# A change to a kernel

A Trainium2 kernel in raw Bass. Each change is traced through the code before it is run; then its result is given, and at the end why.

## The inputs

From the reference program:

~~~python
D_MODEL = 1024
BATCH = 1
SEQ = 512
DEPTH = 1
GRID_W = 64
CTX_LEN = 256
MLA_HEADS = 8
QK_NOPE = 64
QK_ROPE = 32
QK_DIM = QK_NOPE + QK_ROPE
V_DIM = 64
Q_LORA = 384
KV_LORA = 256
ROPE_THETA = 10000.0
Q_BLOCK = 128
F_GROUPS = 4
F_GROUP_DIM = 128
D_F = F_GROUPS * F_GROUP_DIM
OFF_Q = 0
OFF_KV = OFF_Q + Q_LORA
OFF_KPE = OFF_KV + KV_LORA
OFF_F = OFF_KPE + QK_ROPE
OFF_GA = OFF_F + D_F
OFF_GB = OFF_GA + D_MODEL
N_IN = OFF_GB + D_MODEL
N_EXPERTS = 16
D_EXPERT = 512
CAPACITY_FACTOR = 2
EPS = 1e-6
LRU_HEADS = 16
LRU_HEAD_DIM = 64
D_LRU = LRU_HEADS * LRU_HEAD_DIM
SC_GROUPS = 8
SC_GROUP_DIM = 64
D_SC = SC_GROUPS * SC_GROUP_DIM
D_MIX = D_LRU + D_SC
D_IN = 2 * D_LRU + 3 * D_SC
LRU_CONV_WIDTH = 4
SC_CONV_WIDTH = 3
RG_C = 8.0
D_FF = 3 * D_MODEL
FFN_CONV_WIDTH = 3
_drawn_inputs = setup_inputs
def setup_inputs(seed=0):
    out = dict(first_inputs(seed))
    for name, value in second_inputs(seed + 1).items():
        if name != "x":
            out[name + "_2"] = value
    return out
def setup_inputs(seed=0):
    import zlib
    import numpy as np
    out = dict(_drawn_inputs(seed))
    spreads = {}
    factors = {'ctx': 5.746,
     'c_ctx': 4.001,
     'b_mod': 3.425,
     'norm1_g': 8.0,
     'q_a_norm_g': 8.0,
     'kv_a_norm_g': 8.0,
     'w_q_up': 3.367,
     'q_norm_g': 8.0,
     'k_norm_g': 8.0,
     'norm2_g': 7.982,
     'norm1_g_2': 3.651,
     'lru_ba_2': 64.0,
     'lru_bx_2': 64.0,
     'norm2_g_2': 22.408,
     'final_g_2': 7.484,
     'lru_conv_b_2': 8.0}
    for name, (base, spread) in spreads.items():
        noise = np.random.default_rng([zlib.crc32(name.encode()), seed]).standard_normal(out[name].shape)
        drawn = base * np.exp(spread * noise) if base else spread * noise
        out[name] = __import__('jax').numpy.asarray(drawn.astype(out[name].dtype))
    for name, factor in factors.items():
        out[name] = (out[name] * factor).astype(out[name].dtype)
    return out
~~~

## The kernel

This version passes the check below. Parts that the changes do not touch are left out, as marked.

~~~python
import concourse.bass as bass
from concourse import mybir
from contextlib import ExitStack
F32 = mybir.dt.float32
F32R = mybir.dt.float32r
I32 = mybir.dt.int32
U32 = mybir.dt.uint32
ALU = mybir.AluOpType
ACT = mybir.ActivationFunctionType
AX = mybir.AxisListType
P = 128
T = 512
# ... lines 13 to 25 left out
TT = T // P
KT = TK // P
NE = 16
CAP = 2 * T // NE
FE = 512 // P
PAIRS = NE // 2
# ... lines 32 to 48 left out
FH = T // 2
HH = H // 2
# ... lines 51 to 60 left out
COLS = {}
# ... lines 62 to 71 left out
        self.at = {}
    def add(self, *name):
        assert name not in self.at, name
        self.at[name] = len(self.at)
# ... lines 76 to 79 left out
class Plan:
    def __init__(self):
        self.tiles = Order()
        self.bank, self.freed, self.prev = [], [], []
# ... lines 84 to 92 left out
    def add(self, *name, by="dve", raw=(), split=(), bank=None):
        t = len(self.tiles)
        self.tiles.add(*name)
        b = self.banks[(t - self.start) % self.nb] if bank is None else bank
        self.bank.append(b)
        if isinstance(by, str):
            self.counts[by] += 1
            by = (by, self.counts[by])
        self.freed.append(by)
        self.prev.append(self.owner.get(b))
        self.owner[b] = t
        for c in raw:
            self.last_user["raw", c] = t
        for c in split:
            self.last_user["split", c] = t
    def freed_count(self, t):
        return self.freed[t][1]
# ... lines 110 to 119 left out
    def add(split):
        nonlocal ns, nr
        out.append((split, ns if split else nr))
        ns, nr = ns + split, nr + (not split)
# ... lines 124 to 148 left out
def split_steps():
# ... lines 150 to 176 left out
    for i in range(PAIRS):
# ... lines 178 to 192 left out
RES2 = 2 * KD + PAIRS * KD
# ... lines 194 to 201 left out
SQ0 = 5 + QL + KL + 1
X_TOK = [(t, half) for t in range(TT) for half in range(2)]
Y_TILES = [(t, half) for t in range(TT) for half in range(2)]
# ... lines 205 to 211 stand in the diff
    p.add("ssqx_rows", by="act", bank=6)
    p.add("ssq_x", by=("rcol_done", 1), bank=5)
    for g in range(4):
# ... lines 215 to 219 left out
    p.add("ssq_cc", by=("rcol_done", 2), bank=7)
# ... lines 221 to 230 left out
    p.add("ssq_c", by=("rcol_done", 3))
# ... lines 232 to 259 left out
    def four_o(j, bank=None):
# ... lines 261 to 313 left out
    def combine(i, js, banks):
        if i >= 0:
            for j, b in zip(js, banks):
                p.add("combine", i, j, by=("resid_done", 2 * KD + i * KD + j + 1), bank=b)
    p.add("ids", 0, by=("ids_done", 1), bank=5)
    p.add("ids", 1, by=("ids_done", 2), bank=6)
# ... lines 320 to 331 stand in the diff
        combine(i - 1, BEHIND_UP, (6, 7))
        p.add("act_t", i, by=("act_t_done", i + 1), bank=2)
        if i + 1 < PAIRS:
            p.add("xe", i + 1, 1, by="act", bank=6)
        combine(i - 1, BEHIND_ACT, (5,))
        for half in range(2):
            p.add("ye", i, half, by=("lo_done", SPLITS["ye", i, half] + 1), bank=3 + half)
        if i + 3 < PAIRS:
            p.add("ids", i + 3, by=("ids_done", i + 4), bank=7)
    for j in range(KD):
        p.add("combine", PAIRS - 1, j, by=("resid_done", RES2 - KD + j + 1), bank=(7, 6, 0, 1, 2, 5, 0, 1)[j])
    w = SPLIT0["w_in_2"]
    def lru_gates(i):
        p.add("lru_r", i, by="act", bank=R_BANKS[i])
        p.add("lru_i", i, by=("lru_b_done", i + 1), bank=I_BANKS[i])
# ... lines 347 to 374 left out
PLAN = make_plan()
TILE = PLAN.tiles
LAST = PLAN.last_user
# ... lines 378 to 393 left out
def build(nc, stream, cols_d, x_d, ctx_d, router_d, wab_d, rope_d, rope_t_d, rot_d, dftc_d, ident_d, iota_d, xt_d, out):
    with ExitStack() as ctx:
        base = 16512
        def at(name, kb, shape, dt=F32):
            return nc.alloc_sbuf_tensor_at(name, shape, dt, offset=base + int(kb * 1024))
        def sem(name):
            return ctx.enter_context(nc.semaphore(name))
# ... lines 401 to 404 left out
        R = 80
# ... lines 406 to 420 left out
        mx2, mxq, gcol = part(112, 8), part(120, 4), part(128, 8)
# ... lines 422 to 493 left out
        sq_acc = at("sq_acc", R + 52, [P, T])
        sq_acc2 = at("sq_acc2", R + 56, [P, T])
        sq_acc3 = at("sq_acc3", R + 88, [P, T])
# ... lines 497 to 503 stand in the diff
        xe = at("xe", R + 56, [P, 2, KD, P])
        ex_last = at("ex_last", R + 64, [P, CH])
        ye_hi = at("ye_hi", R + 72, [P, 2, D], F32R)
        ye_lo = at("ye_lo", R + 80, [P, 2, D], F32R)
        place = at("place", R + 88, [P, 2, T], F32R)
        act_e = at("act_e", R + 92, [P, 2, FE * P])
        ones_row = at("ones_row", R + 112, [NE, T])
# ... lines 511 to 517 stand in the diff
        tri = at("tri", R + 92, [P, P], F32R)
# ... lines 519 to 529 stand in the diff
        b_hi = at("b_hi", R + 16, [P, KD, T], F32R)
        b_lo = at("b_lo", R + 32, [P, KD, T], F32R)
        conv_u = at("conv_u", R + 84, [P, 3, T])
# ... lines 533 to 554 left out
        psum = nc.alloc_psum_tensor("psum", [P, 8, T], F32)
        first_pre = psum[:, PLAN.bank[TILE["rows", 0]], :]
        raw_full = [sem(f"raw_full{i}") for i in range(NRAW)]
# ... lines 558 to 563 stand in the diff
        w_hi_first = sem("w_hi_first")
        w_lo_first = sem("w_lo_first")
        w_lo_half = sem("w_lo_half")
        tile_full = sem("tile_full")
        freed_act = sem("freed_act")
        freed_dve = sem("freed_dve")
# ... lines 570 to 606 left out
        rcol_done = sem("rcol_done")
        bc_full = sem("bc_full")
        xt_in = sem("xt_in")
        ids_done = sem("ids_done")
# ... lines 611 to 627 left out
        lru_b_done = sem("lru_b_done")
# ... lines 629 to 646 left out
        gl_done = sem("gl_done")
        ffz_done = sem("ffz_done")
        freeing = {"act": freed_act, "dve": freed_dve, "lo_done": lo_done, "resid_done": resid_done,
                   "four_done": four_done, "ids_done": ids_done, "kr_done": kr_done, "qtok_done": qtok_done, "ktok_done": ktok_done, "logit_max": logit_max, "rows_copied": rows_copied, "act_done": act_done, "conv_done": conv_done,
                   "pre_done": pre_done, "accg_done": accg_done, "accu_done": accu_done,
                   "modb_done": modb_done, "silu_e": silu_e, "act_t_done": act_t_done,
                   "rcol_done": rcol_done, "lru_b_done": lru_b_done}
        block = ctx.enter_context(nc.Block())
        def col(name, j=0, n=1):
            return cols[:, COLS[name] + j:COLS[name] + j + n]
        def bank(*name):
            return psum[:, PLAN.bank[TILE[name]], :]
        def full(eng, *name):
            eng.wait_ge(tile_full, TILE[name] + 1)
        @block.sync
        def _(sp):
            sp.dma_start(cols[:], cols_d).then_inc(cols_in, 16)
            def load(n, slot):
                sp.dma_start(raw[:, slot, :], stream[n, :, :]).then_inc(raw_full[slot], 16)
# ... lines 666 to 668 left out
            def load_mod(i):
                sp.dma_start(mod_in[i][:], stream[len(CHUNKS) + PAIRS * EX_CHUNKS + i, :, :]
# ... lines 671 to 708 left out
            for t, half in X_TOK:
                w = slice(half * T, half * T + T)
                sp.wait_ge(freed_act, PLAN.freed_count(TILE["x_tok", t, half]))
# ... lines 712 to 733 left out
        def _(pool):
# ... lines 735 to 744 left out
            def lo(c, slot, raw_slot):
                pool.wait_ge(w_hi_done, c + 1)
                if LAST_SPLIT <= c < LAST_SPLIT + NHL:
                    pool.wait_ge(ex_used, last_in(4 + NHL + slot) + 1)
                if c == LAST_SPLIT + 1:
                    pool.wait_ge(lo_done, SPLITS["g", KD - 1] + 1)
                    w = slice(0, CH // 2)
                    nc.gpsimd.tensor_tensor(w_lo[:, slot, w], raw[:, raw_slot, w], w_hi[:, slot, w].bitcast(F32),
                                            ALU.subtract).then_inc(w_lo_half, 1)
                    w = slice(CH // 2, CH)
                    nc.gpsimd.tensor_tensor(w_lo[:, slot, w], raw[:, raw_slot, w], w_hi[:, slot, w].bitcast(F32),
                                            ALU.subtract).then_inc(w_lo_done, 1)
                    return
                nc.gpsimd.tensor_tensor(w_lo[:, slot, :], raw[:, raw_slot, :], w_hi[:, slot, :].bitcast(F32),
                                        ALU.subtract).then_inc(w_lo_done, 1)
            def gather_tokens():
                pool.wait_ge(xt_in, 16 * len(X_TOK))
                for i in range(PAIRS):
                    pool.wait_ge(ids_done, i + 1)
                    if i >= 4:
                        pool.wait_ge(tile_full, TILE["xe", i - 4, 1] + 1)
                    nc.gpsimd.indirect_dma_start(
                        out=xg[:, i % 4, :], out_offset=None, in_=xt_d,
                        in_offset=bass.IndirectOffsetOnAxis(ap=ids[:, i:i + 1], axis=0)).then_inc(gathered[i % 4], 16)
            def add_probs(h):
# ... lines 770 to 772 left out
                for k in range(1, KT if h < H - 1 else KT - 1):
                    pool.wait_ge(freed_act, PLAN.freed_count(TILE["sT", h, k]))
# ... lines 775 to 786 left out
        def _(pe):
            mm = nc.tensor.matmul
            seen = [0]
            def open_tile(*name):
                t = TILE[name]
                prev = PLAN.prev[t]
                if prev is not None:
                    pe.wait_ge(freeing[PLAN.freed[prev][0]], PLAN.freed_count(prev))
# ... lines 795 to 813 left out
            def done(ins):
                ins.then_inc(tile_full, 1)
# ... lines 816 to 827 left out
            def mod_tile(g):
                o = open_tile("mod", g)
                pe.wait_ge(freed_act, PLAN.freed_count(TILE["rows", g]))
# ... lines 831 to 856 left out
            def wait_rcol():
                rcols[0] += 1
                pe.wait_ge(rcol_done, rcols[0])
            def row_sums(o, src, j):
                return mm(o[32 * (j % 4):32 * (j % 4) + 32, :], ones[:, 0:32], src[:, j, :], start=j < 4, stop=j >= 4)
            def sum_columns(name, rows_name, src, tiles):
                o = open_tile(name)
                pe.wait_ge(freed_act, PLAN.freed_count(TILE[rows_name]))
# ... lines 865 to 953 left out
            pe.wait_ge(freed_dve, PLAN.freed_count(TILE["kpe", 1]))
# ... lines 955 to 957 left out
            for g in range(NF + 1):
                if g < NF:
                    pe.wait_ge(lo_done, SPLITS["f", g] + 1)
                    for half in range(2):
                        o = open_tile("f_ch", g, half)
                        for t in range(2):
                            tok = slice((2 * half + t) * P, (2 * half + t + 1) * P)
# ... lines 965 to 967 left out
                if g == 1:
                    o = open_tile("kr")
                    pe.wait_ge(freed_dve, PLAN.freed_count(TILE["rot_k"]))
# ... lines 971 to 984 left out
            for half in range(2):
                for t in range(TT):
                    o = open_tile("uq", half, t)
                    tok = slice(t * P, t * P + P)
# ... lines 989 to 1011 left out
            def token_rows(o, t, off):
                tok = slice(t * P, t * P + P)
# ... lines 1014 to 1061 left out
            def pv_pair(h, k):
                if k == 0 and h >= 2:
                    pe.wait_ge(o_sum, h - 1)
                pe.wait_ge(freed_act, PLAN.freed_count(TILE["sT", h, k + 1]))
# ... lines 1066 to 1080 left out
            for h in range(H):
                b = h % 2
                for k in range(KT):
                    o = open_tile("sT", h, k)
                    if k == 0:
                        pe.wait_ge(lo_done, SPLITS["k", h, 1] + 1)
                        pe.wait_ge(freed_act, PLAN.freed_count(TILE["mx_row", h]))
                    tok = slice(k * P, k * P + P)
# ... lines 1089 to 1113 left out
            def last_columns(norm, buf, slots):
                pe.wait_ge(sq_done, SQ0 + (norm + 1) * KD)
                columns(psum[:, 7, :], 0, buf[:, (KD - 2) % slots, :], TT, start=False).then_inc(cols_done, 1)
# ... lines 1117 to 1134 left out
            def logit_rows(b):
                pe.wait_ge(resid_done, KD + 4 * b + 4)
                for i in range(4):
                    last = mm(lgr[32 * i:32 * i + 32, :], router_g[:, 4 * b + i, :], x1[:, 4 * b + i, :],
# ... lines 1139 to 1156 left out
            for t in range(TT):
                last = mm(o[:, t * NE:(t + 1) * NE], lg_sb[:, t * P:(t + 1) * P], col("sel", 0, NE), start=True, stop=True)
# ... lines 1159 to 1163 left out
            for t in range(TT):
                last = nc.tensor.transpose(o[0:NE, t * P:(t + 1) * P], aff[:, t, :], ident[:])
# ... lines 1166 to 1171 left out
            for t in range(TT):
                last = nc.tensor.transpose(o[:, t * NE:(t + 1) * NE], work[:, t * P:(t + 1) * P], ident[0:NE, 0:NE])
            done(last)
            pe.wait_ge(freed_act, PLAN.freed_count(TILE["x_tok", TT - 1, 1]))
# ... lines 1176 to 1178 left out
            pe.wait_ge(freed_dve, PLAN.freed_count(TILE["work_t"]))
            mm(o[:, 0:TT * NE], tri[:], chosen_t[:].rearrange("p t e -> p (t e)"), start=True, stop=False)
            for t in range(1, TT):
                last = mm(o[:, t * NE:TT * NE].rearrange("p (t e) -> p t e", e=NE), ones_r[:],
                          chosen_t[:, t - 1:t, :].to_broadcast([P, TT - t, NE]), start=False, stop=t == TT - 1)
# ... lines 1184 to 1192 stand in the diff
                pe.wait_ge(gathered[i % 4], 16 * (i // 4 + 1))
                for k in range(4):
                    last = nc.tensor.transpose(o[:, k * P:(k + 1) * P], xg[:, i % 4, (4 * u + k) * P:(4 * u + k + 1) * P],
                                               ident[:])
                done(last)
            def gate_values(i):
# ... lines 1199 to 1206 stand in the diff
                pe.wait_ge(pair_done, i + 1)
                done(mm(o, pair_r[:, i % 2, :], slots_r[:], start=True, stop=True))
            def combine(i, j, first=False):
                o = open_tile("combine", i, j)
                if j % 4 == 0:
                    pe.wait_ge(lo_done, SPLITS["ye", i, j // 4] + 1)
                ch = slice(j * P, j * P + P)
                ins = mm(o, ye_hi[:, i % 2, ch], place[:, i % 2, :], start=True, stop=False)
                if first:
                    ins.then_inc(ex_used, 1)
                done(mm(o, ye_lo[:, i % 2, ch], place[:, i % 2, :], start=False, stop=True))
# ... lines 1218 to 1220 left out
            def two_blocks(o, x_of, m, k0, ks):
                w = expert_chunk(m)
                for k in (k0, k0 + 1):
                    for e in range(2):
                        last = mm(o[e * CAP:(e + 1) * CAP, :], x_of(k, e), w[:, (2 * (k - k0) + e) * T:(2 * (k - k0) + e + 1) * T],
                                  start=k == 0, stop=k == ks - 1)
# ... lines 1227 to 1232 stand in the diff
            token_ids(1)
            idle_products(16, 0)
            for u in range(2):
                dispatch(0, u)
            token_ids(2)
            for i in range(PAIRS):
                m0 = i * EX_CHUNKS
                def combined(js):
                    if i >= 1:
# ... lines 1242 to 1247 stand in the diff
                for c in range(4):
                    if c % 2 == 0:
                        pe.wait_ge(freed_act, PLAN.freed_count(TILE["xe", i, c // 2]))
# ... lines 1251 to 1259 stand in the diff
                    if c == 3:
                        done(last)
                if i + 1 < PAIRS:
                    dispatch(i + 1, 0)
                combined(BEHIND_UP)
# ... lines 1265 to 1269 left out
                if i + 1 < PAIRS:
                    dispatch(i + 1, 1)
                combined(BEHIND_ACT)
# ... lines 1273 to 1278 left out
                if i + 3 < PAIRS:
                    token_ids(i + 3)
            for j in range(6):
                combine(PAIRS - 1, j, first=j == 0)
            w2 = SPLIT0["w_in_2"]
            def gates(j):
                o_r, o_i = open_tile("lru_r", j), open_tile("lru_i", j)
                pe.wait_ge(conv_done, j + 1)
                for s in range(2):
                    a, b = slice(s * HD, s * HD + HD), slice((1 - s) * HD, (1 - s) * HD + HD)
                    last_r = mm(o_r[a, :], wab[a, 0, j, :], conv_u[a, j % 3, :], start=True, stop=True)
                    if s == 1:
                        done(last_r)
                    last_i = mm(o_i[b, :], wab[a, 1, j, :], conv_u[a, j % 3, :], start=True, stop=True)
# ... lines 1293 to 1295 left out
            def sums_behind(k):
                if k < 2:
                    combine(PAIRS - 1, 6 + k)
# ... lines 1299 to 1335 left out
            def bank_free(q, t):
                t -= 5
                if t < 0 and isinstance(q, int) and q == 0:
                    prev = PLAN.prev[FFN0 + t + 5]
                    pe.wait_ge(freeing[PLAN.freed[prev][0]], PLAN.freed_count(prev))
# ... lines 1341 to 1346 left out
            def quarter(q, behind=lambda t: None, last_half=None):
# ... lines 1348 to 1358 left out
                for t in range(2, FFN_TILES):
# ... lines 1360 to 1372 left out
                    if t == FFN_TILES - 1 and last_half is not None:
                        for s in range(2):
                            if s == 0:
                                bank_free(q, t)
                            for k in range(FQ):
                                tok = slice(s * FH, s * FH + FH)
# ... lines 1379 to 1405 left out
            def token_tile(n):
# ... lines 1407 to 1417 left out
                for k in range(4):
                    w, tok, j = slice(k * P, (k + 1) * P), slice(t * P, (t + 1) * P), half * 4 + k
# ... lines 1420 to 1424 left out
            def half_columns(s):
                tok = slice(s * FH, s * FH + FH)
# ... lines 1427 to 1429 left out
                columns(o, 0, sq_last[:, (KD - 2) % 4, tok], 2, start=False).then_inc(cols_done, 1)
# ... lines 1431 to 1446 left out
        def _(act):
            A = nc.scalar.activation
# ... lines 1449 to 1460 left out
            def take(*name):
                split_weights(TILE[name])
                full(act, *name)
                return bank(*name)
# ... lines 1465 to 1474 left out
            A(cpad[:, :, 0:2], col("cond", 0, 16).rearrange("p (k c) -> p k c", c=2), ACT.Silu).then_inc(silu_done, 1)
# ... lines 1476 to 1614 left out
            def residual_squares(names, buf, base, slots=2, part=None, acc=None):
                for j in range(KD):
# ... lines 1617 to 1619 left out
                    if part is not None:
                        hi(b_hi[:, j, :], x1[:, j, :], scale=col(part, j))
# ... lines 1622 to 1625 left out
                    else:
                        if j > slots:
                            act.wait_ge(sq_added, added[0] + j - slots)
                        dst = buf[:, (j - 1) % slots, :]
# ... lines 1630 to 1637 left out
            A(aff[:], aff[:], ACT.Exp).then_inc(aff_exp, 1)
# ... lines 1639 to 1644 left out
            def dispatched(i, u):
                o = take("xe", i, u)
                for j in range(4):
                    k = 4 * u + j
                    ins = A(xe[:, i % 2, k, :], o[:, j * P:(j + 1) * P], ACT.Identity, bias=mod[:, 3 * KD + k, 0:1],
                            scale=a2[:, k:k + 1])
                ins.then_inc(freed_act, 1)
# ... lines 1652 to 1654 left out
            for i in range(PAIRS):
                full(act, "gate_e", i)
                if i == 0:
                    act.wait_ge(slots_done, 1)
                if i >= 1:
                    act.wait_ge(act_done, i)
                A(gate_s[:], bank("gate_e", i), ACT.Silu).then_inc(silu_e, 1)
# ... lines 1662 to 1668 stand in the diff
                    hi(ye_hi[:, i % 2, half * T:half * T + T], bank("ye", i, half), scale=gcol[:, i:i + 1])
            act.dma_start(wab[:], wab_d).then_inc(wab_in, 16)
            def next_part(j):
                act.wait_ge(resid_done, RES2 - KD + j + 1)
                hi(b_hi[:, j, :], x1[:, j, :], scale=col("norm1_g_2", j))
# ... lines 1674 to 1676 left out
            split_weights(TILE["combine", PAIRS - 1, 1])
# ... lines 1678 to 1684 left out
            split_weights(TILE["combine", PAIRS - 1, KD - 1] + 1)
            act.wait_ge(group_summed, 2)
            A(sum_rows[:], psum[:, 6, :], ACT.Copy).then_inc(rows_copied, 1)
            def lru_gates(j):
                A(lru_a[:, j, :], take("lru_r", j), ACT.Sigmoid, bias=col("lru_ba_2", j)).then_inc(freed_act, 1)
                o = take("lru_i", j)
                for s in range(2):
                    a, b = slice(s * HD, s * HD + HD), slice((1 - s) * HD, (1 - s) * HD + HD)
                    ins = A(lru_b[a, j, :], o[b, :], ACT.Sigmoid, bias=cols[a, COLS["lru_bx_2"] + j:COLS["lru_bx_2"] + j + 1])
                ins.then_inc(lru_i_done, 1)
                act.wait_ge(freed_act, PLAN.freed_count(TILE["lru_r", j]))
# ... lines 1696 to 1757 left out
            for j in range(KD - 1):
# ... lines 1759 to 1762 left out
                A(x_gain[:, j, :], x1[:, j, :], ACT.Copy, scale=col("final_g_2", j)).then_inc(x_gain_done, 1)
            def last_square(s):
                tok = slice(s * FH, s * FH + FH)
# ... lines 1766 to 1768 left out
                A(sq_last[:, (KD - 2) % 4, tok], x1[:, KD - 1, tok], ACT.Square).then_inc(sq_done, 1)
# ... lines 1770 to 1773 left out
            def first_half(t):
                act.wait_ge(rcol_done, 7 + t // 2)
# ... lines 1776 to 1786 left out
        def _(dve):
            V = nc.vector
            n = [0]
            def link(ins):
                n[0] += 1
                ins.then_inc(dve_seq, 1)
                dve.wait_ge(dve_seq, n[0])
            def pre_(ins):
                ins.then_inc(pre_done, 1)
# ... lines 1796 to 1798 left out
            def take(*name):
                full(dve, *name)
                return bank(*name)
            def free(ins):
                ins.then_inc(freed_dve, 1)
            V.memset(eps, EPS).then_inc(z_done, 1)
            def mod_evac(g):
# ... lines 1806 to 1810 left out
                dve.wait_ge(freed_dve, PLAN.freed_count(TILE["mod", g]))
# ... lines 1812 to 1815 left out
            def modulation_b(c):
# ... lines 1817 to 1825 left out
                for k in range(1, KD):
                    ins = V.scalar_tensor_tensor(out=acc if k < KD - 1 else macc[:, c % 4, :, :], in0=w[:, :, k, :],
# ... lines 1828 to 1830 left out
                ins.then_inc(macc_done, 1)
            def inverse_norms(src, n, groups):
# ... lines 1833 to 1835 left out
                newton(v_, t, y, rcol[:, 0:n]).then_inc(rcol_done, 1)
# ... lines 1837 to 1912 left out
            dve.wait_ge(freed_dve, PLAN.freed_count(TILE["kpe", 1]))
            def evac_lo(dst, hi_part, *name):
                o = take(*name)
                dve.wait_ge(hi_done, SPLITS[name] + 1)
                V.tensor_tensor(dst, o, hi_part.bitcast(F32), ALU.subtract).then_inc(lo_done, 1)
# ... lines 1918 to 1935 left out
            for g in range(NF + 1):
                if g < NF:
                    for half in range(2):
                        o = take("f_ch", g, half)
                        dve.wait_ge(hi_done, SPLITS["f_ch", g, half] + 1)
                        V.tensor_tensor(fc_lo[:, g % 2, half, :, :], o.rearrange("p (t c) -> p t c", t=2),
                                        fc_hi[:, g % 2, half, :, :].bitcast(F32), ALU.subtract).then_inc(lo_done, 1)
                if g >= 1:
                    dve.wait_ge(freed_act, PLAN.freed_count(TILE["four_s", g - 1]))
# ... lines 1945 to 1947 left out
                    V.tensor_tensor(y[:, T - 1:FH:-1], o[:, 1:FH], s[:, 1:FH], ALU.subtract).then_inc(four_done, 1)
# ... lines 1949 to 1954 left out
            def q_sums(half):
                v_ = bank("uq", half, 0)[:, QW:QW + TT * HH]
                for t in range(TT):
# ... lines 1958 to 1961 left out
                    ins = V.tensor_reduce(v_[:, t * HH:(t + 1) * HH], sqs_q[:, n % 2, :].rearrange("p (h d) -> p h d", h=HH),
                                          AX.X, ALU.add)
                    ins.then_inc(qsum_done, 1)
# ... lines 1965 to 1968 left out
            def q_rows(half):
                if half == 1:
                    full(dve, "uq", 1, TT - 1)
                for t in range(TT):
# ... lines 1973 to 1979 left out
                    for f in range(2):
                        ins = V.tensor_tensor(q_sw[:, :, :, f, :], o_sw[:, :, :, 1 - f, :],
# ... lines 1982 to 2000 left out
            def four_gate(j):
                o = take("four_o", j)
                dve.wait_ge(freed_act, PLAN.freed_count(TILE["gb", j]))
# ... lines 2004 to 2021 left out
            for t in range(KT):
# ... lines 2023 to 2025 left out
                V.tensor_tensor(k_tok[t][:, :, NOPE:QK], kr_tok[:, t, :].unsqueeze(1).to_broadcast([P, H, ROPE]),
                                r.to_broadcast([P, H, ROPE]), ALU.mult).then_inc(ktok_done, 1)
            full(dve, "v", KT - 1)
            V.memset(q_lo[1][QK:QK + 1, :].bitcast(F32), 0.0).then_inc(v_done, 1)
            def head_lo(h):
                b = h % 2
                for name, dst, hi_, tile, w, g in ((("q", h), q_lo[b], q_hi[b], ("qT", h), slice(0, T), "q_gain"),
# ... lines 2033 to 2035 left out
                    V.scalar_tensor_tensor(out=dst[0:QK, w], in0=bank(*tile)[0:QK, 0:w.stop - w.start],
                                           scalar=cols[0:QK, COLS[g]:COLS[g] + 1], in1=hi_[0:QK, w].bitcast(F32),
                                           op0=ALU.mult, op1=ALU.subtract).then_inc(lo_done, 1)
            def maxima(h, behind=None):
# ... lines 2040 to 2045 left out
                dve.wait_ge(freed_dve, PLAN.freed_count(TILE["mx", h, TT - 1, 1]))
                V.tensor_reduce(mxq, mx2.rearrange("p (q s) -> p q s", s=2), AX.X, ALU.max).then_inc(mx_done, 1)
# ... lines 2048 to 2052 left out
            def pair_output(j):
                dve.wait_ge(freed_act, PLAN.freed_count(TILE["sums", j]))
# ... lines 2055 to 2082 left out
            V.tensor_tensor(router_g[:, :, 0:NE], router[:], a2.unsqueeze(2).to_broadcast([P, KD, NE]), ALU.mult).then_inc(router_g_done, 1)
            for j in range(KD + 1):
                if j < KD:
# ... lines 2086 to 2089 left out
                    dve.wait_ge(freed_dve, PLAN.freed_count(TILE["attn_o", j]))
# ... lines 2091 to 2093 left out
            def residual(j, name, base, scale=None):
                o = take(*name)
                if scale is None:
                    ins = V.tensor_tensor(x1[:, j, :], o, x1[:, j, :], ALU.add)
                else:
                    ins = V.scalar_tensor_tensor(out=x1[:, j, :], in0=o, scalar=scale, in1=x1[:, j, :],
                                                 op0=ALU.mult, op1=ALU.add)
                ins.then_inc(resid_done, 1)
            nrms, added = [0], [0]
            def add_square(norm, j, acc, buf, slots):
# ... lines 2104 to 2106 left out
                V.tensor_tensor(acc[:], acc[:], buf[:, (j - 1) % slots, :], ALU.add).then_inc(sq_added, 1)
# ... lines 2108 to 2119 left out
            def low_part(part, k, gain):
                dve.wait_ge(hi_done, SPLITS[part, k] + 1)
                V.scalar_tensor_tensor(out=b_lo[:, k, :], in0=x1[:, k, :], scalar=col(gain, k),
                                       in1=b_hi[:, k, :].bitcast(F32), op0=ALU.mult, op1=ALU.subtract)\
                    .then_inc(lo_done, 1)
            def next_residual(j):
                residual(j, ("combine", PAIRS - 1, j), RES2 - KD, mod[:, 5 * KD + j, 0:1])
# ... lines 2127 to 2135 left out
            lam = col("lru_lambda_2", 0, LRU)
            link(V.tensor_scalar(sp_s, lam, -1.0, None, ALU.mult))
            V.tensor_tensor(sp_z, lam, sp_s, ALU.max).then_inc(sp_done, 1)
# ... lines 2139 to 2145 stand in the diff
                add_square(0, j, sq_acc, sq, 2)
            inverse()
            dve.wait_ge(rcol_done, 4)
            lg = take("logits")[:, 0:TT * NE].rearrange("p (t e) -> p t e", t=TT)
            link(V.tensor_tensor(aff[:], lg, rcol[:, 0:TT].unsqueeze(2).to_broadcast([P, TT, NE]), ALU.mult))
            link(V.tensor_tensor(aff[:], aff[:], shift_r.unsqueeze(1).to_broadcast([P, TT, NE]), ALU.add))
            link(V.tensor_reduce(aff_m[:], aff[:], AX.X, ALU.max))
            V.tensor_tensor(aff[:], aff[:], aff_m[:].unsqueeze(2).to_broadcast([P, TT, NE]), ALU.subtract).then_inc(logit_max, 1)
            dve.wait_ge(aff_exp, 1)
            link(V.tensor_reduce(aff_s[:], aff[:], AX.X, ALU.add))
            link(V.reciprocal(aff_s[:], aff_s[:]))
            V.tensor_tensor(aff[:], aff[:], aff_s[:].unsqueeze(2).to_broadcast([P, TT, NE]), ALU.mult).then_inc(aff_done, 1)
            o = take("aff_t")[0:NE, :]
            for r in range(CAP // 8):
                src = o if r == 0 else work[:]
                link(V.max(top8[:], src))
                ins = V.match_replace(out=work[:], in_to_replace=top8[:], in_values=src, imm_value=-1.0)
                if r == 0:
                    free(ins)
                    dve.wait_ge(freed_dve, PLAN.freed_count(TILE["aff_t"]))
                elif r < CAP // 8 - 1:
                    link(ins)
                else:
                    ins.then_inc(work_done, 1)
            free(V.tensor_scalar(chosen_t[:].rearrange("p t e -> p (t e)"), take("work_t")[:, 0:TT * NE], 0.0, None, ALU.is_lt))
            dve.wait_ge(freed_dve, PLAN.freed_count(TILE["work_t"]))
            free(V.tensor_tensor(slots_tok[:].rearrange("p t e -> p (t e)"), take("ranks")[:, 0:TT * NE],
                                 chosen_t[:].bitcast(F32).rearrange("p t e -> p (t e)"), ALU.mult))
# ... lines 2174 to 2180 stand in the diff
                                    iota[:].unsqueeze(1).to_broadcast([P, 2, CAP]), ALU.is_equal).then_inc(picks_done, 1)
# ... lines 2182 to 2188 stand in the diff
            token_ids(1)
# ... lines 2190 to 2203 stand in the diff
            picks(2)
            picks(3)
            dve.wait_ge(act_seq, 4)
# ... lines 2207 to 2218 left out
            link(V.tensor_scalar(nc8, sp_p, -8.0, None, ALU.mult))
            token_ids(2)
            for i in range(PAIRS):
# ... lines 2222 to 2236 stand in the diff
                if i >= 1:
                    combined(i - 1, BEHIND_UP[0])
                full(dve, "act_t", i)
                V.tensor_copy(act_e[:, i % 2, :], bank("act_t", i)).then_inc(act_t_done, 1)
                if i >= 1:
                    for j in (*BEHIND_UP[1:], *BEHIND_ACT):
                        combined(i - 1, j)
                if i + 4 < PAIRS:
                    picks(i + 4)
                for half in range(2):
                    if half == 1 and i + 3 < PAIRS:
                        token_ids(i + 3)
                    if half == 1 and i == PAIRS - 1:
# ... lines 2250 to 2252 left out
                    V.scalar_tensor_tensor(out=ye_lo[:, i % 2, w], in0=bank("ye", i, half), scalar=gcol[:, i:i + 1],
                                           in1=ye_hi[:, i % 2, w].bitcast(F32), op0=ALU.mult, op1=ALU.subtract)\
# ... lines 2255 to 2263 left out
            def lru_conv(j):
                o = take("lru_x", j)
                link(V.tensor_tensor(o, o, rstd, ALU.mult))
                if j >= 3:
                    full(dve, "lru_i", j - 3)
                    dve.wait_ge(lru_b_done, j - 2)
                u = conv_u[:, j % 3, :]
                tap = lambda k: col("lru_conv_w_2", k * LRU + j)
                link(V.tensor_scalar(u, o, tap(3), col("lru_conv_b_2", j), ALU.mult, ALU.add))
# ... lines 2273 to 2278 left out
            def lru_gates(j):
                dve.wait_ge(lru_i_done, j + 1)
                V.tensor_tensor(lru_b[:, j, :], lru_b[:, j, :], conv_u[:, j % 3, :], ALU.mult).then_inc(lru_b_done, 1)
# ... lines 2282 to 2289 left out
            for j in range(SC):
# ... lines 2291 to 2297 left out
                dve.wait_ge(freed_dve, PLAN.freed_count(TILE["sc_c", j]))
# ... lines 2299 to 2306 left out
                dve.wait_ge(freed_dve, PLAN.freed_count(TILE["sc_x", j]))
# ... lines 2308 to 2334 left out
            for q in range(QUARTERS):
# ... lines 2336 to 2358 left out
                if q == 0:
                    V.tensor_scalar(diag_g[:], ident[:], col("final_g_2", KD - 1), None, ALU.mult).then_inc(diag_done, 1)
# ... lines 2361 to 2364 left out
            def half_residual(s):
                dve.wait_ge(tile_full, TILE["ff_o", QUARTERS - 1, KD - 1] + 1 + s)
                tok = slice(s * FH, s * FH + FH)
                V.tensor_tensor(x1[:, KD - 1, tok], psum[:, LAST_BANKS[s], 0:FH], x1[:, KD - 1, tok], ALU.add)\
                    .then_inc(resid_done, 1)
            def half_inverse(s):
# ... lines 2371 to 2379 left out
                V.scalar_tensor_tensor(out=rcol[:, 2 * s:2 * s + 2], in0=t_, scalar=1.5, in1=y, op0=ALU.add, op1=ALU.mult)\
                    .then_inc(rcol_done, 1)
            def second_half(t):
                dve.wait_ge(rcol_done, 7 + t // 2)
# ... lines 2384 to 2525 left out
~~~

## The check

Each version is built for the chip and then run in the instruction-level simulator with its race detector on. The run must end, and the outputs must be finite and agree with the reference within bounds. A version can fail by a data race, a semaphore race, a deadlock, NaN or inf, wrong values, a read of memory that it has not written, or a refusal by the build. The simulator fills memory that was never written with NaN and refuses most reads of bytes that still belong to an earlier tile.

## Change 1, to the kernel above

~~~diff
--- before.py
+++ after.py
@@ -205,7 +205,8 @@
 Y_BANKS = (0, 2, 1, 3, 4, 0, 5, 1)
 LAST_BANKS = (4, 5)
 SUM_BANKS = (7, 6)
-BEHIND_YE, BEHIND_GATE, BEHIND_UP, BEHIND_ACT = (0, 1, 2), (3, 4), (5, 6), (7,)
+BEHIND_YE, BEHIND_UP, BEHIND_ACT = (0, 1, 2, 3, 4), (5, 6), (7,)
+OWN_GATES = 2
 def make_plan():
     p = Plan()
     s1 = SPLIT0["s1"]
@@ -320,12 +321,17 @@
     p.add("xe", 0, 0, by="act", bank=7)
     p.add("xe", 0, 1, by="act", bank=5)
     p.add("ids", 2, by=("ids_done", 3), bank=6)
+    def places(i):
+        if i < OWN_GATES:
+            p.add("gates", i, bank=5)
+        p.add("onehot", i, bank=6)
     for i in range(PAIRS):
-        combine(i - 1, BEHIND_YE, (5, 6, 7))
+        combine(i - 1, BEHIND_YE, (5, 6, 7, 1, 2))
+        if i >= 1:
+            places(i)
         p.add("gate_e", i, by=("silu_e", i + 1), bank=0)
-        p.add("gates", i, bank=5)
-        p.add("onehot", i, bank=6)
-        combine(i - 1, BEHIND_GATE, (7, 5))
+        if i == 0:
+            places(i)
         p.add("up_e", i, by=("act_done", i + 1), bank=1)
         if i + 1 < PAIRS:
             p.add("xe", i + 1, 0, by="act", bank=5)
@@ -497,7 +503,6 @@
         router_g = at("router_g", R + 88, [P, KD, 32])
         lg_sb = at("lg_sb", R + 90, [P, T])
         xg = at("xg", R + 32, [P, 4, D])
-        tokid = at("tokid", R + 126.5 + 184 / 256, [P, TT, 2], F32R)
         ids = at("ids", R + 126.5 + 192 / 256, [P, PAIRS], U32)
         h2t = at("h2t", R + 56, [P, TT, D])
         pick_tok = at("pick_tok", R + 48, [P, 4, TT, P], F32R)
@@ -511,7 +516,7 @@
         work = at("work", R + 114, [NE, T])
         chosen = at("chosen", R + 116, [NE, T])
         slots = at("slots", R + 118, [NE, T])
-        slots_r = at("slots_r", R + 120, [NE, T], F32R)
+        slots_r = at("slots_r", R + 120, [P, T], F32R)
         gate_s = at("gate_s", R + 112, [P, T])
         act_r = at("act_r", R + 114, [P, T])
         aff = at("aff", R + 122, [P, TT, NE])
@@ -519,11 +524,11 @@
         ones_r = at("ones_r", R + 92.5, [P, P], F32R)
         chosen_t = at("chosen_t", R + 93, [P, TT, NE], F32R)
         slots_tok = at("slots_tok", R + 122.25, [P, TT, NE])
-        pair_r = at("pair_r", R + 117, [NE, 2, P], F32R)
+        pair_r = at("pair_r", R + 117, [P, 2, P], F32R)
         aff_m = at("aff_m", R + 122.5625, [P, TT])
         aff_s = at("aff_s", R + 122.59375, [P, TT])
         top8 = at("top8", R + 122.625, [NE, 8])
-        affs = at("affs", R + 116, [P, TT, 2 * NE], F32R)
+        tok_affs = at("tok_affs", R + 116, [P, TT, PAIRS, 6], F32R)
         lru_a = at("lru_a", R + 0, [P, LRU, T])
         lru_v = at("lru_v", R + 48, [P, LRU, T])
         lru_b = at("lru_b", R + 64, [P, LRU, T])
@@ -558,6 +563,7 @@
         ex_full = [sem(f"ex_full{i}") for i in range(NEX)]
         ex_used = sem("ex_used")
         affs_done = sem("affs_done")
+        gcol_done = sem("gcol_done")
         pair_done = sem("pair_done")
         w_hi_done = sem("w_hi_done")
         w_lo_done = sem("w_lo_done")
@@ -1184,9 +1190,12 @@
             done(last)
             def token_ids(i):
                 o = open_tile("ids", i)
+                n = 2 if i < OWN_GATES else 6
+                if n == 6:
+                    pe.wait_ge(affs_done, 1)
                 for t in range(TT):
                     pe.wait_ge(picks_done, TT * i + t + 1)
-                    last = mm(o[:, 0:2], pick_tok[:, i % 4, t, :], tokid[:, t, :], start=t == 0, stop=t == TT - 1)
+                    last = mm(o[:, 0:n], pick_tok[:, i % 4, t, :], tok_affs[:, t, i, 0:n], start=t == 0, stop=t == TT - 1)
                 done(last)
             def dispatch(i, u):
                 o = open_tile("xe", i, u)
@@ -1199,8 +1208,7 @@
                 o = open_tile("gates", i)
                 pe.wait_ge(affs_done, 1)
                 for t in range(TT):
-                    last = mm(o[:, 0:4], pick_tok[:, i % 4, t, :], affs[:, t, 4 * i:4 * i + 4],
-                              start=t == 0, stop=t == TT - 1)
+                    last = mm(o[:, 0:4], pick_tok[:, i % 4, t, :], tok_affs[:, t, i, 2:6], start=t == 0, stop=t == TT - 1)
                 done(last)
             def onehot(i):
                 o = open_tile("onehot", i)
@@ -1227,6 +1235,10 @@
                         if k == k0 and e == 0 and m >= 1:
                             last.then_inc(ex_used, 1)
                 return last
+            def places(i):
+                if i < OWN_GATES:
+                    gate_values(i)
+                onehot(i)
             idle_products(3, 0)
             token_ids(0)
             idle_products(1, 0)
@@ -1242,6 +1254,8 @@
                         for j in js:
                             combine(i - 1, j)
                 combined(BEHIND_YE)
+                if i >= 1:
+                    places(i)
                 x_of = lambda k, e: xe[:, i % 2, k, e * CAP:(e + 1) * CAP]
                 a_of = lambda k, e: act_e[:, i % 2, k * P + e * CAP:k * P + (e + 1) * CAP]
                 o = open_tile("gate_e", i)
@@ -1251,9 +1265,8 @@
                     last = two_blocks(o, x_of, m0 + c, 2 * c, KD)
                     if c == 3:
                         done(last)
-                gate_values(i)
-                onehot(i)
-                combined(BEHIND_GATE)
+                if i == 0:
+                    places(i)
                 o = open_tile("up_e", i)
                 for c in range(4):
                     last = two_blocks(o, x_of, m0 + 4 + c, 2 * c, KD)
@@ -1662,7 +1675,7 @@
                 if i + 1 < PAIRS:
                     dispatched(i + 1, 0)
                     dispatched(i + 1, 1)
-                act.wait_ge(freed_dve, PLAN.freed_count(TILE["gates", i]))
+                act.wait_ge(gcol_done, i + 1)
                 for half in range(2):
                     split_weights(TILE["ye", i, half])
                     full(act, "ye", i, half)
@@ -2139,7 +2152,10 @@
             dve.wait_ge(x_again, 16)
             V.memset(ones_row[:], 1.0)
             V.tensor_copy(ones_r[:], ones[:])
-            V.tensor_copy(tokid[:].rearrange("p t c -> p (t c)"), col("tok", 0, 2 * TT))
+            V.tensor_copy(tok_affs[:, :, :, 0:2], col("tok", 0, 2 * TT).rearrange("p (t c) -> p t c", c=2).unsqueeze(2)
+                          .to_broadcast([P, TT, PAIRS, 2]))
+            V.memset(slots_r[:].bitcast(F32), 0.0)
+            V.memset(pair_r[:].bitcast(F32), 0.0)
             V.tensor_tensor_scan(tri[:], ones[:], ident[:], 0.0, ALU.mult, ALU.add).then_inc(tri_done, 1)
             for j in range(KD):
                 residual(j, ("merged", j), KD, mod[:, 2 * KD + j, 0:1])
@@ -2174,7 +2190,7 @@
             dve.wait_ge(freed_dve, PLAN.freed_count(TILE["ranks"]))
             def picks(i):
                 if i >= 4:
-                    full(dve, "gates", i - 4)
+                    full(dve, "ids", i - 4)
                 for t in range(TT):
                     V.tensor_tensor(pick_tok[:, i % 4, t, :].rearrange("p (e c) -> p e c", e=2),
                                     slots_tok[:, t, 2 * i:2 * i + 2].unsqueeze(2).to_broadcast([P, 2, CAP]),
@@ -2182,7 +2198,17 @@
             def combined(i, j):
                 residual(j, ("combine", i, j), 0, mod[:, 5 * KD + j, 0:1])
             def token_ids(i):
-                V.tensor_copy(ids[:, i:i + 1], take("ids", i)[:, 0:1]).then_inc(ids_done, 1)
+                o = take("ids", i)
+                if i >= OWN_GATES:
+                    gate_columns(i, o[:, 2:6])
+                V.tensor_copy(ids[:, i:i + 1], o[:, 0:1]).then_inc(ids_done, 1)
+            def gate_columns(i, o):
+                V.tensor_reduce(gcol[0:CAP, i:i + 1], o[0:CAP, 0:2], AX.X, ALU.add)
+                return V.tensor_reduce(gcol[CAP:P, i:i + 1], o[CAP:P, 2:4], AX.X, ALU.add)
+            def places(i):
+                if i < OWN_GATES:
+                    free(gate_columns(i, take("gates", i)))
+                free(V.tensor_scalar(place[:, i % 2, :], take("onehot", i), col("slot"), None, ALU.is_equal))
             picks(0)
             token_ids(0)
             picks(1)
@@ -2190,14 +2216,19 @@
             dve.wait_ge(work_done, 1)
             link(V.tensor_scalar(chosen[:], work[:], 0.0, None, ALU.is_lt))
             link(V.tensor_tensor_scan(slots[:], ones_row[:], chosen[:], 0.0, ALU.mult, ALU.add))
-            ins = V.tensor_tensor(slots_r[:], slots[:], chosen[:], ALU.mult)
+            ins = V.tensor_tensor(slots_r[0:NE, :], slots[:], chosen[:], ALU.mult)
             ins.then_inc(slots_done, 1)
             dve.wait_ge(slots_done, 1)
-            aff_2 = affs[:].rearrange("p t (e s) -> p t e s", s=2)
-            link(V.tensor_copy(aff_2[:, :, :, 0], aff[:]))
-            V.tensor_tensor(aff_2[:, :, :, 1], aff[:], aff_2[:, :, :, 0].bitcast(F32), ALU.subtract).then_inc(affs_done, 1)
+            aff_2 = aff[:].rearrange("p t (i e) -> p t i e", e=2)
+            for t in range(TT):
+                ins = V.tensor_copy(tok_affs[:, t, :, 2:6:2], aff_2[:, t, :, :])
+            link(ins)
+            for t in range(TT):
+                ins = V.tensor_tensor(tok_affs[:, t, :, 3:6:2], aff_2[:, t, :, :], tok_affs[:, t, :, 2:6:2].bitcast(F32),
+                                      ALU.subtract)
+            ins.then_inc(affs_done, 1)
             def pair_rows(i):
-                V.tensor_copy(pair_r[:, i % 2, :].rearrange("p (e c) -> p e c", e=2),
+                V.tensor_copy(pair_r[0:NE, i % 2, :].rearrange("p (e c) -> p e c", e=2),
                               ident[0:NE, 2 * i:2 * i + 2].unsqueeze(2).to_broadcast([NE, 2, CAP])).then_inc(pair_done, 1)
             pair_rows(0)
             pair_rows(1)
@@ -2222,15 +2253,9 @@
                 if i >= 1:
                     for j in BEHIND_YE:
                         combined(i - 1, j)
-                o = take("gates", i)
-                V.tensor_reduce(gcol[0:CAP, i:i + 1], o[0:CAP, 0:2], AX.X, ALU.add)
-                free(V.tensor_reduce(gcol[CAP:P, i:i + 1], o[CAP:P, 2:4], AX.X, ALU.add))
-                free(V.tensor_scalar(place[:, i % 2, :], take("onehot", i), col("slot"), None, ALU.is_equal))
+                places(i)
                 if i + 2 < PAIRS:
                     pair_rows(i + 2)
-                if i >= 1:
-                    for j in BEHIND_GATE:
-                        combined(i - 1, j)
                 full(dve, "up_e", i)
                 dve.wait_ge(silu_e, i + 1)
                 V.tensor_tensor(act_r[:], bank("up_e", i), gate_s[:], ALU.mult).then_inc(act_done, 1)
~~~

### Trace

1. The diff in order.
 - Tables: `BEHIND_YE` becomes (0..4), `BEHIND_GATE` goes, `OWN_GATES = 2`.
 - Plan: combine banks become (5, 6, 7, 1, 2); `places(i)` stands before `gate_e` for i >= 1, and a "gates" tile exists only for i < 2.
 - SBUF: `tokid` and `affs` go; `tok_affs` [P, 4, 8, 6] stands at R+116; `slots_r` and `pair_r` grow to 128 partitions.
 - Semaphores: a new name, `gcol_done`.
 - PE: "ids" products have 2 or 6 columns, and for 6 wait on `affs_done`; `places` moves.
 - ACT: the wait before the "ye" halves moves from `freed_dve` to `gcol_done`.
 - DVE setup: a broadcast fill of columns 0:2 and two memsets.
 - DVE later: `picks` waits on "ids"; `token_ids`, `gate_columns` and `places` are new or rewritten; `tok_affs` columns 2:6 are filled; `pair_rows` writes partitions 0:16.

2. Plan order against PE order. For i = 1 the plan adds combine(0, 0..4) on banks 5, 6, 7, 1, 2, then gates 1 on 5, onehot 1 on 6, gate_e 1 on 0, up_e 1 on 1. PE issues `combined(BEHIND_YE)`, `places(1)`, gate_e, up_e: the same order. Bank 1 was last up_e 0, freed by `act_done` 1; bank 2 was act_t 0, freed by `act_t_done` 1. Both were incremented by DVE before it reaches the combines. For i = 0, gate_e precedes places on both sides. For i = 7 there is no gates tile on either side. The orders agree.

3. DVE consumer order. In trip i >= 1 DVE runs the five combined residuals, then `places(i)`, then `full(dve, "up_e", i)`, which follows PE's tile order. Gates 0 and 1 still free through `free(gate_columns(...))`, matching `by="dve"`; onehot frees once each trip. For i >= 2 the gate columns come from the "ids" tile, and `ids_done` is incremented by the copy issued after both reductions of that bank. No early release of the bank is seen.

4. Does reuse of `pick_tok` slots lose a reader? `picks(4)` waits for ids 0, but gates 0 also reads slot 0. DVE calls `picks(i + 4)` in trip i, after `places(0)` has taken gates 0. Trip 1 does the same for slot 1. From i = 2 the ids product is the only reader. This closes on `take("gates", i)`.

5. New waits on PE: `token_ids(2)` waits for `affs_done` 1. DVE reaches that increment after `work_done`, the `chosen`/`slots` scans and the affinity copies. Before it DVE needs only ids 0 and 1, which PE has issued earlier. No cycle arises here.

6. Shapes. `tok_affs[:, t, :, 2:6:2]` selects columns 2 and 4, [P, 8, 2], equal to `aff_2[:, t, :, :]`; `3:6:2` selects 3 and 5. The product with `2:6` gives hi, lo of expert 0, then hi, lo of expert 1; the reductions over 0:2 on partitions 0..63 and 2:4 on 64..127 match. The fill has [P, 4, 8, 2] on both sides. Onehot now contracts 128 rows: rows 16..127 come from the two zero memsets, rows 0..15 from `pair_rows` and the `slots_r[0:NE, :]` product. Earlier owners of those bytes on partitions 16..127 stand in lines left out.

7. Bytes at R+116. `tok_affs` takes 4 * 8 * 6 * 4 = 768 bytes per partition, R+116 to R+116.75. `chosen` [16, 512] takes R+116 to R+118 on partitions 0..15. Question: do the token numbers survive? They are filled before the merged residuals. Then DVE runs picks(0), token_ids(0), picks(1), token_ids(1), and only then `link(V.tensor_scalar(chosen[:], work[:], 0.0, ...))`. That overwrites columns 0:2 on partitions 0..15 with 0 or 1. The later copies rewrite only columns 2:6. So ids 2 to 7 would read a false number for tokens with p < 16 in each tile. The old `tokid` lay at R+126.5+184/256, apart from `chosen`. This is a real fault of value: ids stay 0 or 1 for those tokens, finite and in range. It shows only if the run ends. The write is ordered: DVE took ids 1, so PE's earlier reads are complete, and ids 2 waits for `affs_done`.

8. `pair_r` at R+117 also lies under `chosen`, on partitions 0..15. `pair_rows(0)` and `pair_rows(1)` rewrite both slots there after `chosen` is last read by the `slots_r` product. This overlap does no harm.

9. Now the ACT wait `act.wait_ge(gcol_done, i + 1)`. Who increments it? `gate_columns` issues two `V.tensor_reduce` and returns the second with no `then_inc`. In `places`, i < 2, `free(...)` is `ins.then_inc(freed_dve, 1)`. In `token_ids`, i >= 2, the returned instruction is dropped, and the only increment following is `ids_done`. The onehot comparison also goes through `free`. The remaining changed DVE statements increment `slots_done`, `affs_done`, `pair_done` and, through `link`, `dve_seq`. `gcol_done` is declared by this diff and is not in the `freeing` table, so the unchanged lines left out, written before the name existed, cannot increment it.

10. Trip i = 0: ACT takes gate_e 0, increments `silu_e`, later evacuates xe 1, then waits for `gcol_done` >= 1 while the value is 0. Its instruction stream stops. The Trainium skill's overview gives each engine its own stream, joined only by semaphores, so nothing else can release it. `ye_hi[:, 0, ...]` is never written; DVE's `ye_lo` needs it and PE's combine(0, 0) waits for `lo_done` of ye 0. All three stop. The skill's page on hangs names an unsatisfiable semaphore wait as a usual cause.

11. Weighing. The value fault of step 7 is certain too, but needs the outputs to be compared. The wait of step 9 has no producer on any schedule and stops the run in the first expert pair. No race or NaN was found on the printed path before it. The forecast is a hang at ACT's first `gcol_done` wait.

Verdict before the run: it deadlocks (chance of passing: 2 in 100).

### Result

The version read memory that it had not written, or went out of bounds.

~~~text
RuntimeError: Attempt to read data for sbuf tensor tok_affs_184 (id: 141) accessed memory that's potentially conflicting with
  - chosen_170 (line 404, 
~~~

## Trying a fix

Step 7 found it: the read of tok_affs_184 meets chosen_170, the [16, 512] tile at R + 116; the message is cut after line 404. Columns 0:2 need a refill once chosen is dead, with tokid kept for ids 0 and 1. Step 9's missing producer is mended too.

~~~diff
--- before.py
+++ after.py
@@ -504,4 +504,5 @@
         lg_sb = at("lg_sb", R + 90, [P, T])
         xg = at("xg", R + 32, [P, 4, D])
+        tokid = at("tokid", R + 126.5 + 184 / 256, [P, TT, 2], F32R)
         ids = at("ids", R + 126.5 + 192 / 256, [P, PAIRS], U32)
         h2t = at("h2t", R + 56, [P, TT, D])
@@ -564,5 +565,4 @@
         ex_used = sem("ex_used")
         affs_done = sem("affs_done")
-        gcol_done = sem("gcol_done")
         pair_done = sem("pair_done")
         w_hi_done = sem("w_hi_done")
@@ -1196,5 +1196,6 @@
                 for t in range(TT):
                     pe.wait_ge(picks_done, TT * i + t + 1)
-                    last = mm(o[:, 0:n], pick_tok[:, i % 4, t, :], tok_affs[:, t, i, 0:n], start=t == 0, stop=t == TT - 1)
+                    src = tokid[:, t, :] if n == 2 else tok_affs[:, t, i, :]
+                    last = mm(o[:, 0:n], pick_tok[:, i % 4, t, :], src, start=t == 0, stop=t == TT - 1)
                 done(last)
             def dispatch(i, u):
@@ -1676,5 +1677,8 @@
                     dispatched(i + 1, 0)
                     dispatched(i + 1, 1)
-                act.wait_ge(gcol_done, i + 1)
+                if i < OWN_GATES:
+                    act.wait_ge(freed_dve, PLAN.freed_count(TILE["gates", i]))
+                else:
+                    act.wait_ge(ids_done, i + 1)
                 for half in range(2):
                     split_weights(TILE["ye", i, half])
@@ -2153,6 +2157,5 @@
             V.memset(ones_row[:], 1.0)
             V.tensor_copy(ones_r[:], ones[:])
-            V.tensor_copy(tok_affs[:, :, :, 0:2], col("tok", 0, 2 * TT).rearrange("p (t c) -> p t c", c=2).unsqueeze(2)
-                          .to_broadcast([P, TT, PAIRS, 2]))
+            V.tensor_copy(tokid[:].rearrange("p t c -> p (t c)"), col("tok", 0, 2 * TT))
             V.memset(slots_r[:].bitcast(F32), 0.0)
             V.memset(pair_r[:].bitcast(F32), 0.0)
@@ -2220,4 +2223,6 @@
             ins.then_inc(slots_done, 1)
             dve.wait_ge(slots_done, 1)
+            V.tensor_copy(tok_affs[:, :, :, 0:2], col("tok", 0, 2 * TT).rearrange("p (t c) -> p t c", c=2).unsqueeze(2)
+                          .to_broadcast([P, TT, PAIRS, 2]))
             aff_2 = aff[:].rearrange("p t (i e) -> p t i e", e=2)
             for t in range(TT):
~~~

The fill now follows the wait for slots_done, after the last read of chosen, and affs_done covers all six columns. ACT waits on freed_dve for gates 0 and 1 and on ids_done for later pairs, whose copy follows both reductions. tokid returns to its former 32 bytes. The risk left is the wider slots_r and pair_r over left-out tiles on partitions 16 to 127, which the first fault could hide; a pass is likely. Chance of passing: 77 in 100.

The patched version passed the check.

The run confirms that the refill after `slots_done`, the separate `tokid` for ids 0 and 1 and ACT's new waits suffice together; no run tested any of them alone, and the patched version was not run on a chip. The patch cures the fault, because columns 0:2 are written after the last read of `chosen`. It gives up part of the change: `tokid` stays as a tile of its own for ids 0 and 1, and `gcol_done` is gone.

## Why change 1 failed

The deciding rule is the check's own: most reads of bytes that belong to another tile are refused, this one among them. The message names no reading instruction. Likely it is the `token_ids(2)` product with n = 6, the first read of columns 0:2 after the write of `chosen`; the gates products read only columns 2:6.

In the kernel before the change, `tokid` lay elsewhere, and `affs`, at the address of `chosen`, was written only after the last read of `chosen`.

The second fault, which no run showed, falls under another rule: a wait for a count needs an increment. Before the change ACT waited on the count of `freed_dve` for the gates tile, which `free(...)` supplied.

On a chip (not run) the token numbers on partitions 0 to 15 would be 0 or 1 by the code's arithmetic, and wrong rows would be gathered.

The trace in hindsight. Step 7 found the overlap with the right bytes and order, but closed it with "It shows only if the run ends." It treated the overwrite as a matter of value alone, while the simulator stops the product at its read. Step 11 repeated this: "needs the outputs to be compared".

The ranking then failed. `token_ids(2)` stands on PE before the loop over `PAIRS`, while ACT's `gcol_done` wait stands inside trip 0. Comparing those two places would have put the read first.

Steps 9 and 10 describe a real second fault: no printed line increments `gcol_done`, and the hang would have followed (not run). The patched version does not have it, since ACT there waits on `freed_dve` for pairs 0 and 1 and on `ids_done` for the rest. Steps 4 and 8 hold on a recount.

To carry over. When a buffer moves onto a scratch region and part of it is now filled earlier, check each later write by the region's other names, column by column, up to the last read. An overwrite through another name that no later fill replaces is, for most reads, met at the read itself in this simulator, so rank it by where that read is issued.
